# A change to a kernel

A Trainium2 kernel in raw Bass. Each change is traced through the code before it is run; then its result is given, and at the end why.

## The inputs

From the reference program:

~~~python
D_MODEL = 1024
BATCH = 1
SEQ = 512
DEPTH = 2
N_HEADS = 4
HEAD_DIM = D_MODEL // N_HEADS
BLOCK = 128
D_FF = 2816
N_EXPERTS = 8
TOP_K = 2
D_FF_EXPERT = D_FF // 4
PLE_DIM = 256
N_A = DEPTH // 2
N_B = DEPTH - N_A
N_DENSE = (DEPTH + 1) // 2
N_MOE = DEPTH // 2
DEEPNORM_ALPHA = (2.0 * DEPTH) ** 0.25
DEEPNORM_BETA = (8.0 * DEPTH) ** -0.25
FORGET_BIAS_INIT = 2.0
LN_EPS = 1e-5
kernel_name = "yoco_stickbreak_fox_moe_deepnorm"
_drawn_inputs = setup_inputs
def setup_inputs(seed: int = 0) -> dict:
    key = jax.random.key(seed)
    ks = jax.random.split(key, 20)
    d = D_MODEL
    f32 = jnp.float32
    sd = d ** -0.5
    beta = DEEPNORM_BETA
    nrm = lambda k, shape: jax.random.normal(k, shape, f32)
    x = nrm(ks[0], (BATCH, SEQ, d))
    p = nrm(ks[1], (DEPTH, BATCH, SEQ, PLE_DIM))
    qkv_col_scale = jnp.concatenate([jnp.ones((2 * d,), f32), jnp.full((d,), beta, f32)])
    a_w_qkv = nrm(ks[2], (N_A, d, 3 * d)) * sd * qkv_col_scale
    a_w_o = nrm(ks[3], (N_A, d, d)) * sd * beta
    kvf_col_scale = jnp.concatenate([jnp.ones((d,), f32), jnp.full((d,), beta, f32),
                                     jnp.ones((N_HEADS,), f32)])
    kvf_w = nrm(ks[4], (d, 2 * d + N_HEADS)) * sd * kvf_col_scale
    kvf_b_f = FORGET_BIAS_INIT + 0.1 * nrm(ks[5], (N_HEADS,))
    b_w_q = nrm(ks[6], (N_B, d, d)) * sd
    b_w_o = nrm(ks[7], (N_B, d, d)) * sd * beta
    ffn_w_gu = nrm(ks[8], (N_DENSE, d, 2 * D_FF)) * sd
    ffn_w_down = nrm(ks[9], (N_DENSE, D_FF, d)) * (D_FF ** -0.5) * beta
    moe_w_router = nrm(ks[10], (N_MOE, d, N_EXPERTS)) * sd
    moe_w_gu = nrm(ks[11], (N_MOE, N_EXPERTS, d, 2 * D_FF_EXPERT)) * sd
    moe_w_down = nrm(ks[12], (N_MOE, N_EXPERTS, D_FF_EXPERT, d)) * (D_FF_EXPERT ** -0.5) * beta
    ple_w_proj = nrm(ks[13], (DEPTH, PLE_DIM, d)) * (PLE_DIM ** -0.5) * beta
    ple_w_gate = nrm(ks[14], (DEPTH, d, d)) * sd
    ln_g = 1.0 + 0.02 * nrm(ks[15], (DEPTH, 2, d))
    ln_b = 0.02 * nrm(ks[16], (DEPTH, 2, d))
    return {"x": x, "p": p, "a_w_qkv": a_w_qkv, "a_w_o": a_w_o,
            "kvf_w": kvf_w, "kvf_b_f": kvf_b_f, "b_w_q": b_w_q, "b_w_o": b_w_o,
            "ffn_w_gu": ffn_w_gu, "ffn_w_down": ffn_w_down,
            "moe_w_router": moe_w_router, "moe_w_gu": moe_w_gu, "moe_w_down": moe_w_down,
            "ple_w_proj": ple_w_proj, "ple_w_gate": ple_w_gate,
            "ln_g": ln_g, "ln_b": ln_b}
def setup_inputs(seed=0):
    import zlib
    import numpy as np
    out = dict(_drawn_inputs(seed))
    spreads = {}
    factors = {'kvf_b_f': 64.0}
    for name, (base, spread) in spreads.items():
        noise = np.random.default_rng([zlib.crc32(name.encode()), seed]).standard_normal(out[name].shape)
        drawn = base * np.exp(spread * noise) if base else spread * noise
        out[name] = jnp.asarray(drawn.astype(out[name].dtype))
    for name, factor in factors.items():
        out[name] = (out[name] * factor).astype(out[name].dtype)
    return out
~~~

## The kernel

This version passes the check below. Parts that the changes do not touch are left out, as marked.

~~~python
from contextlib import ExitStack
import concourse.bass as bass
from concourse import mybir
F32 = mybir.dt.float32
R32 = mybir.dt.float32r
U32 = mybir.dt.uint32
I32 = mybir.dt.int32
ACT = mybir.ActivationFunctionType
ALU = mybir.AluOpType
AX = mybir.AxisListType
P = 128
SEQ = 512
D = 1024
KD = D // P
TT = SEQ // P
# ... lines 16 to 19 left out
KF = FF // P
NE = 8
FE = 704
FW = 512
FR = FE - FW
KE = -(-FE // P)
# ... lines 26 to 34 left out
RAW = 4
SPLIT = 2
DEEP = 4
CH = 1536
# ... lines 39 to 47 left out
BASE, SIZE, COUNT, NEXT_SIZE = {}, {}, {}, {}
# ... lines 49 to 60 left out
def by_tiles(eng, count, body):
    with eng.If(count < 2):
        body(1)
    with eng.Else():
        with eng.If(count < 3):
            body(2)
        with eng.Else():
            body(4)
def experts(nc, eng):
    return nc.Fori(0, NE, engines=[eng.engine], hint_back_edge=True, head_slot={eng.engine: 0})
# ... lines 71 to 74 left out
def low_count(e, c):
    return L0 + 12 * e + c + 1
def chunk_size(c):
    return (1536, 1536, 1024, 1536, 1536, 1024)[c] if c < 6 else 1536
def rest_bank(t, n):
# ... lines 80 to 85 stand in the diff
    return half * (2 if n <= 2 else 4) + t
def share(t, n):
    return 1 if t < n - 1 else TT - n + 1
DRAINED, _n = {}, 0
for _name in ("q0", "k0", "v0", "o0", "gu", "down", "proj0", "gate0", "q1", "k1", "v1", "o1", "proj1", "turn", "gate1"):
# ... lines 91 to 93 left out
for _name in ("q0", "k0", "gu", "q1", "k1"):
    OUT_HI[_name] = _n
    _n += COUNT[_name]
EARLY = ("q0", "o0", "gu", "gate0", "q1", "o1")
# ... lines 98 to 122 left out
def build(nc, x, p, a_w_qkv, a_w_o, kvf_w, kvf_b_f, b_w_q, b_w_o, ffn_w_gu, ffn_w_down,
          moe_w_router, moe_w_gu, moe_w_down, ple_w_proj, ple_w_gate, ln_g, ln_b, out):
    with ExitStack() as ctx:
        base = (nc.sbuf_base + 63) // 64 * 64
        place = [base]
        def at(name, shape, dt, offset):
            return nc.alloc_sbuf_tensor_at(name, shape, dt, offset=offset)
# ... lines 130 to 136 left out
        def sem(name):
            return ctx.enter_context(nc.semaphore(name))
        x_exact = sb("x_exact", [P, KD, SEQ])
        work0 = place[0]
        x_hi = sb("x_hi", [P, KD, SEQ], R32)
        x_lo = sb("x_lo", [P, KD, SEQ], R32)
        raw = [sb(f"raw{i}", [P, CH]) for i in range(RAW)]
        w_hi = [sb(f"w_hi{i}", [P, CH], R32) for i in range(SPLIT)]
        w_lo = [sb(f"w_lo{i}", [P, CH], R32) for i in range(SPLIT)]
# ... lines 146 to 190 left out
        tiles_f = [sb(f"tiles_f{i}", [P, NE + 1]) for i in range(2)]
        tiles_i = sb("tiles_i", [P, NE + 1], I32)
# ... lines 193 to 195 left out
        G = (place[0] + 63) // 64 * 64
        KB = 1024
# ... lines 198 to 214 left out
        he = at("he", [P, TT, KE * P], F32, G + 16 * KB)
        het_hi = at("het_hi", [P, KE, SEQ], R32, G + 28 * KB)
        het_lo = at("het_lo", [P, KE, SEQ], R32, G + 40 * KB)
        xg = at("xg", [P, TT, D], F32, G + 52 * KB)
        x_rows = at("x_rows", [P, TT, D], F32, G + 68 * KB)
        y_tok = [at(f"y_tok{t}", [P, D], F32, (y_mem if t < 2 else G + 8 * KB) + 4 * t * KB) for t in range(TT)]
# ... lines 221 to 226 left out
        store_i = at("store_i", [P, TT], I32, G + 92 * KB + 640)
# ... lines 228 to 230 left out
        tile_ids = at("tile_ids", [P, SLOT_TILES], F32, G + 43 * KB)
        spare = at("spare", [P, 1], F32, G + 43 * KB + 256)
        logits_e = at("logits_e", [NE, SEQ], F32, G + 94 * KB)
        place_c = at("place_c", [P, SLOT_TILES], F32, G + 93 * KB + 256)
        past = [at(f"past{i}", [P, SLOT_TILES], F32, G + 93 * KB + 512 + 256 * i) for i in range(2)]
        w_hi += [at(f"w_hi{i}", [P, CH], R32, G + (68 + 12 * (i - SPLIT)) * KB) for i in range(SPLIT, DEEP)]
        w_lo += [at(f"w_lo{i}", [P, CH], R32, G + (74 + 12 * (i - SPLIT)) * KB) for i in range(SPLIT, DEEP)]
        g_row = at("g_row", [P, D], F32, G + 52 * KB)
        b_row = at("b_row", [P, D], F32, G + 56 * KB)
        y_one = at("y_one", [P, TT, D], F32, G + 16 * KB)
        y_two = at("y_two", [P, TT, D], F32, G + 32 * KB)
        row_stats = at("row_stats", [P, 5, TT], F32, G + 92 * KB + 672)
        proj_tok = at("proj_tok", [P, TT, D], F32, G)
        x_mem = base
# ... lines 245 to 249 left out
        gate_hi = w_hi + [at(f"gate_hi{i}", [P, 2 * 512], R32, lo_mem + 4 * i * KB) for i in range(RAW)]
        gate_lo = w_lo + [at(f"gate_lo{i}", [P, 2 * 512], R32, raw_mem + 6 * i * KB) for i in range(RAW)]
# ... lines 252 to 264 left out
        WB = [(m + 1) * P for m in range(TT)]
        OB = [sum(WB[:m]) for m in range(TT)]
        bank = [ctx.enter_context(nc.psum_tensor(f"bank{i}", [P, 512], F32)) for i in range(8)]
        x_dram = nc.dram_tensor("x_dram", (SEQ, D), F32, kind="Internal").ap()
        y_dram = nc.dram_tensor("y_dram", (2 * SEQ + P, D), F32, kind="Internal").ap()
# ... lines 270 to 278 left out
        chunk_done = sem("chunk_done")
# ... lines 280 to 350 left out
        split_step = sem("split_step")
        one_hot = sem("one_hot")
        list_done = sem("list_done")
        list_step = sem("list_step")
# ... lines 355 to 360 stand in the diff
        xg_turned = sem("xg_turned")
        xg_hi_ready = sem("xg_hi_ready")
        xg_ready = sem("xg_ready")
        silu_ready = sem("silu_ready")
        he_ready = sem("he_ready")
        he_turned = sem("he_turned")
        het_hi_ready = sem("het_hi_ready")
        het_ready = sem("het_ready")
        banks_out = sem("banks_out")
        rows_stored = sem("rows_stored")
        y_stored = sem("y_stored")
        y_free = sem("y_free")
# ... lines 373 to 402 left out
        def _(sp_eng):
# ... lines 404 to 466 left out
            q0 = BASE["moe"] // RAW
# ... lines 468 to 474 left out
            with experts(nc, sp_eng) as e:
                for c in range(6):
# ... lines 477 to 479 left out
                    src = moe_w_gu[0][bass.ds(e, 1), k0 * P:(k0 + nk) * P, col:col + FW]
# ... lines 481 to 483 left out
                for c in (6, 7):
                    s, raw_at = c % SLOTS, flat(c % SLOTS, 4, 2 * FR)
                    src = moe_w_gu[0][bass.ds(e, 1), (c - 6) * 4 * P:(c - 5) * 4 * P, :]
# ... lines 487 to 491 left out
                for c in range(4):
                    full, r0, col = (3, 2)[c // 2], c // 2 * 3 * P, c % 2 * 512
                    raw_free(e, 8 + c)
                    src = moe_w_down[0][bass.ds(e, 1), r0:r0 + full * P, col:col + 512]
# ... lines 496 to 498 left out
                    if c >= 2:
                        src = moe_w_down[0][bass.ds(e, 1), (KE - 1) * P:FE, col:col + 512]
# ... lines 501 to 517 left out
            sp_eng.wait_ge(y_stored, 16 * TT * NE)
            for t in range(TT):
                if t == 2:
                    sp_eng.wait_ge(x3_turned, 2)
                sp_eng.dma_start(y_one[:, t, :], y_dram[t * P:(t + 1) * P, :]).then_inc(y_first_loaded[t], 16)
                sp_eng.dma_start(y_two[:, t, :], y_dram[SEQ + t * P:SEQ + (t + 1) * P, :]).then_inc(y_loaded[t], 16)
# ... lines 524 to 535 left out
        def _(pool):
# ... lines 537 to 548 left out
            for t, op, fill, mult, step in cuts:
                pool.affine_select(out=t[:, :], in_=t[:, :], pattern=[[step, P]], compare_op=op, fill=fill,
                                   base=0, channel_multiplier=mult).then_inc(built, 1)
# ... lines 552 to 565 left out
            first_count = pool.value_load(tiles_i[0:1, 0:1], min_val=1, max_val=TT)
            pool.wait_ge(list_ready, 1)
            pool.wait_ge(rows_stored, 16 * TT)
            def gather_rows(rows, count_e):
                def body(n):
                    for t in range(n):
                        pool.indirect_dma_start(
                            xg[:, t, :], None, x_dram,
                            bass.IndirectOffsetOnAxis(ap=rows[:, t:t + 1], axis=0)
                        ).then_inc(xg_loaded, 16 * share(t, n))
                by_tiles(pool, count_e, body)
            def gather(e, indexed_to):
                pool.tensor_copy(gather_i[:, :], token_i[:, bass.ds(TT * e, TT)]).then_inc(indexed, 1)
# ... lines 579 to 592 stand in the diff
            gather(1, 1)
            with nc.Fori(0, NE - 1, engines=[pool.engine], hint_back_edge=True, head_slot={pool.engine: 0}) as e:
                pool.wait_ge(xg_turned, TT * e + 2 * TT)
                gather(e + 2, 2 * e + 2)
                store_rows(e, 2 * e + 3)
                pool.wait_ge(y_stored, 16 * TT * e + 16 * TT)
                pool.nop().then_inc(y_free, 1)
            store_rows(NE - 1, 2 * NE)
            pool.wait_ge(y_stored, 16 * TT * NE)
            pool.nop().then_inc(y_free, 1)
        @block.tensor
        def _(pe):
            def mm3(o, s_hi, s_lo, m_hi, m_lo, start, stop):
                pe.matmul(o, s_hi, m_hi, start=start, stop=False, skip_group_check=True)
                pe.matmul(o, s_hi, m_lo, start=False, stop=False, skip_group_check=True)
                return pe.matmul(o, s_lo, m_hi, start=False, stop=stop, skip_group_check=True)
# ... lines 609 to 617 left out
            def tiles(name, m_hi, m_lo, ahead=0, slots=SPLIT, arriving=None, between={}, mixed_before=None):
                def step(q, i, j, last):
                    if arriving is not None and isinstance(i, int) and i == 0 and j < 2:
# ... lines 621 to 625 left out
                        for k in range(KD + LAG):
                            if k in (0, LAG):
                                weights(q, k // LAG)
                            if k < KD:
                                pe.wait_ge(turned_lo if name == "q0" else x_ready, arriving + k + 1)
                            for c, kk in ((0, k), (1, k - LAG)):
                                if 0 <= kk < KD:
# ... lines 633 to 635 left out
                                    if kk == KD - 1:
                                        mm.then_inc(chunk_done, 1)
# ... lines 638 to 654 left out
                    mm.then_inc(chunk_done, 1)
# ... lines 656 to 658 left out
            def value_chunk(l, c):
# ... lines 660 to 662 left out
                for t in range(TT):
                    for k in range(4):
                        w, kk = slice(k * 256, (k + 1) * 256), c % 2 * 4 + k
# ... lines 666 to 670 left out
                mm.then_inc(chunk_done, 1)
# ... lines 672 to 732 left out
            tiles("q0", x_hi, x_lo, arriving=0, between={3: turn_ln})
            tiles("k0", x_hi, x_lo, ahead=1)
            def scores_a(h):
                for g, n in enumerate(reversed(range(TT))):
# ... lines 737 to 745 left out
                    pe.matmul(bank[g][:, 0:P], turn_r[:, :], mask_r[:, :], start=False, stop=True,
                              skip_group_check=True).then_inc(z_done, 1)
# ... lines 748 to 790 left out
            def down_step(q, i, j, last):
# ... lines 792 to 794 left out
                for k in range(KF // 2):
                    w, kk = slice(k * P, (k + 1) * P), j % 2 * (KF // 2) + k
# ... lines 797 to 826 left out
            def scores_b(h):
                pe.wait_ge(sides_ready, h + 1)
                for m in range(TT):
# ... lines 830 to 839 left out
                    pe.matmul(bank[m][:, m * P:WB[m]], turn_r[:, :], mask_r[:, :],
                              start=False, stop=True, skip_group_check=True).then_inc(z2_done, 1)
# ... lines 842 to 892 left out
            for m in range(TT):
                mm = pe.matmul(bank[7][:, (m + 1) * NE:(TT + 1) * NE].rearrange("p (t e) -> p t e", e=NE), ones[:, :],
                               sel_any[:, m:m + 1, :].to_broadcast([P, TT - m, NE]), start=False, stop=m == TT - 1,
                               skip_group_check=True)
# ... lines 897 to 910 left out
            def count(e):
                return pe.value_load(tiles_i[0:1, bass.ds(e, 1)], min_val=1, max_val=TT)
# ... lines 913 to 920 left out
            def turn_x(e, count_e):
                def body(n):
                    pe.wait_ge(first_turned, e + 1)
                    pe.nop().then_inc(xg_turned, share(0, n))
                    for t in range(1, n):
                        if t >= 2:
                            pe.wait_ge(xg_ready, TT * e + t - 1)
# ... lines 928 to 954 stand in the diff
                    pe.wait_ge(he_ready, 8 * e + half * TT + t + 1)
                    for i, k in enumerate(range(KE)[hidden_tiles(half)]):
                        mm = pe.transpose(bank[hidden_bank(half, t, n)][:, i * P:(i + 1) * P],
                                          he[:, t, k * P:(k + 1) * P], ident[:, :])
                    mm.then_inc(he_turned, share(t, n))
            def expert(e):
                here, after = count(e), count(e + 1)
                def body(n):
                    for c in range(8):
                        expert_weights(e, c)
                        if c == 0:
                            pe.wait_ge(xg_ready, TT * e + TT)
                            pe.wait_ge(banks_out, 8 * e + (4 if n <= 2 else 8))
                        if c == 3:
                            pe.wait_ge(banks_out, 8 * e + 8)
# ... lines 970 to 976 stand in the diff
                    expert_weights(e, 8)
                    pe.wait_ge(het_ready, 8 * e + TT)
                    if n > 2:
                        pe.wait_ge(he_ready, 8 * e + 2 * TT)
                    for t in range(n):
                        mm = second_half(t, 0, n)
                    mm.then_inc(chunk_done, 1)
                    turn_hidden(e, 1, n)
                    if n <= 2:
# ... lines 986 to 988 left out
                        mm.then_inc(chunk_done, 1)
                    if n > 2:
                        pe.wait_ge(het_ready, 8 * e + 2 * TT)
                    turn_first(e + 1)
                    pe.wait_ge(het_ready, 8 * e + 2 * TT)
                    turn_x(e + 1, after)
                    for c in range(2 if n <= 2 else 1, 4):
# ... lines 996 to 1000 left out
                        mm.then_inc(chunk_done, 1)
                by_tiles(pe, here, body)
            pe.wait_ge(list_ready, 1)
            def turn_all(n):
                for t in range(n):
# ... lines 1006 to 1010 left out
                    if t == 0:
                        mm.then_inc(first_turned, 1)
                        pe.wait_ge(first_turned, 1)
                        pe.nop().then_inc(xg_turned, share(0, n))
                    else:
                        mm.then_inc(xg_turned, share(t, n))
# ... lines 1017 to 1020 left out
            pe.wait_ge(banks_out, 8 + 8 * NE)
# ... lines 1022 to 1049 left out
        def _(act):
            def split_hi(q, j, n, last64=None):
                act.wait_ge(raw_loaded[j], 16 * (q + 1))
                if not isinstance(q, int) or 4 * q + j >= SPLIT:
                    act.wait_ge(chunk_done, 4 * q + j - 1)
                if last64 is None:
                    act.copy(w_hi[j % 2][:, 0:n], raw[j][:, 0:n]).then_inc(hi_ready, 1)
                else:
                    act.wait_ge(last_loaded[j // 2], last64)
                    act.copy(w_hi[j % 2][:, 0:1024], raw[j][:, 0:1024])
                    act.copy(w_hi[j % 2][0:FE_LAST, 1024:1536], raw[j][0:FE_LAST, 1024:1536]).then_inc(hi_ready, 1)
# ... lines 1061 to 1194 left out
            tiles_hi("q0", q_hi, SCALE)
# ... lines 1196 to 1232 left out
            def gu_step(q, i, j, last):
# ... lines 1234 to 1241 left out
                act.wait_ge(chunk_done, 4 * q + j + 1)
                act.activation(h_tmp[j // 2][:, :], bank[j - 1][:, :], ACT.Silu).then_inc(gated, 1)
                act.wait_ge(hidden, m + 1)
                act.copy(h_hi[:, m, :], h_tmp[j // 2][:, :]).then_inc(out_hi, 2)
# ... lines 1246 to 1263 left out
            def turned_b(h, m):
                act.wait_ge(w_turned, TT * h + m + 1)
                src = bank[m][:, 0:WB[m]].rearrange("p (n t) -> p n t", t=P)
                act.copy(wt[:, 0:m + 1, DT * h, m * P:(m + 1) * P], src).then_inc(wt_hi_ready, 1)
# ... lines 1268 to 1284 left out
            def rows_out(j):
                act.wait_ge(chunk_done, BASE["proj1"] + j + 1)
# ... lines 1287 to 1292 left out
            for t in range(TT):
                act.wait_ge(rows_turned, t + 1)
                act.copy(x_rows[:, t, 0:512], bank[ROW_BANKS[t]][:, :])
                act.copy(x_rows[:, t, 512:1024], bank[ROW_BANKS[t] + 1][:, :]).then_inc(rows_copied, 1)
# ... lines 1297 to 1307 left out
            q0 = BASE["moe"] // RAW
            act.wait_ge(tiles_ready, 1)
            def count(e):
                return act.value_load(tiles_i[0:1, bass.ds(e, 1)], min_val=1, max_val=TT)
            def x_high(e, count_e):
                def body(n):
                    for t in range(n):
                        if t:
# ... lines 1316 to 1324 stand in the diff
                e, c = (e, c) if c < 12 else (e + 1, c - 12)
                j, s = c % DEEP, ring[c % SLOTS]
                act.wait_ge(raw_loaded[c % SLOTS], 16 * slot_loads(e, c))
                act.wait_ge(chunk_done, L0 + 12 * e + c + 1 - DEEP)
                if c in (10, 11):
                    act.wait_ge(last_loaded[c - 10], 16 * e + 16)
                if c in (6, 7):
                    act.wait_ge(rest_loaded[c - 6], 16 * e + 16)
                n = chunk_size(c)
                act.copy(w_hi[j][:, 0:n], s[:, 0:n]).then_inc(hi_ready, 1)
# ... lines 1335 to 1357 stand in the diff
            def second_product(e, count_e):
                def body(n):
                    for c in range(2, 4):
                        deep_hi(e, 8 + c + DEEP - 1)
                        act.wait_ge(chunk_done, 4 * q0 + 12 * e + 8 + c + 1)
# ... lines 1363 to 1370 stand in the diff
                by_tiles(act, count_e, body)
            act.wait_ge(rows_stored, 16 * TT)
            act.wait_ge(chunk_done, 4 * q0)
            deep_hi(0, 1)
            act.activation(x_back[0][:, :], x_rows[:, 0, :], ACT.Copy, scale=ALPHA).then_inc(x_scaled, 1)
            x_high(0, count(0))
            act.wait_ge(x_scaled, 1)
            deep_hi(0, 2)
            act.nop().then_inc(banks_out, 8)
            act.wait_ge(padded, 1)
            act.preload_act_table_set("silu_and_others")
            with experts(nc, act) as e:
                here, after = count(e), count(e + 1)
# ... lines 1384 to 1386 left out
            def gate_high(c):
                s, n = c if c < SLOTS else c - RAW, SIZE["gate1"]
                act.wait_ge(raw_loaded[s], 16 * ((L0 // RAW if s < RAW else 0) + 12 // SLOTS * NE + (1 if c < SLOTS else 2)))
                if c == RAW - 1:
                    act.wait_ge(chunk_done, BASE["gate1"])
                else:
                    act.wait_ge(xg_ready, TT * NE + TT)
                act.copy(gate_hi[c][:, 0:n], ring[s][:, 0:n]).then_inc(hi_ready, 1)
# ... lines 1395 to 1438 left out
        def _(dve):
            def minus(dst, a, b):
                return dve.tensor_tensor(dst, a, b, ALU.subtract)
            def split_lo(q, j, n, last64=False):
                dve.wait_ge(hi_ready, 4 * q + j + 1)
                if last64:
                    minus(w_lo[j % 2][:, 0:1024], raw[j][:, 0:1024], w_hi[j % 2][:, 0:1024].bitcast(F32))
                    minus(w_lo[j % 2][0:FE_LAST, 1024:1536], raw[j][0:FE_LAST, 1024:1536],
                          w_hi[j % 2][0:FE_LAST, 1024:1536].bitcast(F32)).then_inc(lo_ready, 1)
                else:
                    minus(w_lo[j % 2][:, 0:n], raw[j][:, 0:n], w_hi[j % 2][:, 0:n].bitcast(F32)).then_inc(lo_ready, 1)
# ... lines 1450 to 1461 left out
            def low(dst, psum, hi, scale=1.0):
                return dve.scalar_tensor_tensor(out=dst, in0=psum, scalar=scale, in1=hi.bitcast(F32),
                                                op0=ALU.mult, op1=ALU.subtract)
# ... lines 1465 to 1605 left out
            tiles_lo("q0", q_hi, q_lo, SCALE, between={3: copy_ln})
# ... lines 1607 to 1684 left out
            def sides():
# ... lines 1686 to 1692 left out
                low(t_side[32:64, :], c[32:64, :], t_side[32:64, :]).then_inc(side_step, 1)
# ... lines 1694 to 1702 left out
            def weights_b(h, m):
# ... lines 1704 to 1708 left out
                dve.tensor_scalar(z, z, row_inv[:, m:m + 1], None, ALU.mult).then_inc(w_ready, 1)
            def turned_b(h, m):
                dve.wait_ge(wt_hi_ready, TT * h + m + 1)
                src = bank[m][:, 0:WB[m]].rearrange("p (n t) -> p n t", t=P)
                t = slice(m * P, (m + 1) * P)
                low(wt[:, 0:m + 1, DT * h + 1, t], src, wt[:, 0:m + 1, DT * h, t]).then_inc(wt_ready, 1)
# ... lines 1715 to 1756 left out
            dve.tensor_tensor(sel_any[:, 0:TT, :], sel[:, 0, :, :], sel[:, 1, :, :], ALU.add).then_inc(route_step, 1)
            dve.wait_ge(ranked, 1)
            for t in range(TT):
                op = dve.tensor_tensor(slot_all[:, t, :], bank[7][:, t * NE:(t + 1) * NE], lane_slots[:, :], ALU.add)
            op.then_inc(slot_step, 1)
            counts = bank[7][:, TT * NE:(TT + 1) * NE]
            for b in tiles_f:
                dve.memset(b[:, NE:], 1.0)
            dve.tensor_scalar(tiles_f[0][:, 0:NE], counts, float(P), 1.0, ALU.is_gt, ALU.add).then_inc(slot_step, 1)
# ... lines 1766 to 1772 stand in the diff
                dve.tensor_reduce(slot_f[:, c, :], sel[:, c, :, :], AX.X, ALU.add)
            dve.scalar_tensor_tensor(out=tiles_f[0][:, 0:NE], in0=counts, scalar=3.0 * P, in1=tiles_f[1][:, 0:NE],
                                     op0=ALU.is_gt, op1=ALU.add).then_inc(slot_step, 1)
            dve.wait_ge(slot_step, 4)
            dve.tensor_copy(slot_i[:, :, :], slot_f[:, :, :]).then_inc(slots_ready, 1)
            dve.tensor_copy(tiles_i[:, :], tiles_f[0][:, :]).then_inc(tiles_ready, 1)
# ... lines 1779 to 1786 left out
            dve.scalar_tensor_tensor(out=place_d[:, :, :], in0=place_f[:, :, :], scalar=-2.0 * SEQ, in1=part_f[0][:, :, :],
                                     op0=ALU.add, op1=ALU.subtract).then_inc(split_step, 1)
            dve.wait_ge(split_step, 3)
            dve.wait_ge(built, BUILT + 3)
            for c in range(2):
                for t in range(TT):
                    dve.tensor_scalar(tile_hot[:, c, t, :], tile_ids[:, :], part_f[1][:, c, t:t + 1], place_d[:, c, t:t + 1],
                                      ALU.is_equal, ALU.mult)
                    dve.tensor_scalar(lane_hot[:, c, t, :], lane_ids[:, :], part_f[0][:, c, t:t + 1], None, ALU.is_equal
                                      ).then_inc(one_hot, 1)
            def read_list():
                dve.wait_ge(list_done, 1)
                dve.tensor_scalar(place_c[:, :], bank[6][:, 0:SLOT_TILES], spare[:, 0:1], None, ALU.add).then_inc(list_step, 1)
                dve.wait_ge(list_step, 1)
                dve.tensor_copy(place_i[:, :], place_c[:, :])
                for i in range(2):
                    op = dve.tensor_scalar(past[i][:, :], place_c[:, :], float(SEQ * (i + 1)), -float(SEQ), ALU.is_ge, ALU.mult)
                op.then_inc(list_step, 1)
                dve.wait_ge(list_step, 2)
                dve.tensor_tensor(past[0][:, :], past[0][:, :], past[1][:, :], ALU.add).then_inc(list_step, 1)
                dve.wait_ge(list_step, 3)
                dve.tensor_tensor(token_i[:, :], past[0][:, :], place_c[:, :], ALU.add).then_inc(list_ready, 1)
# ... lines 1809 to 1811 left out
            dve.tensor_scalar(g_sum[:, :], g_exp[:, :], 1.0, None, ALU.add).then_inc(gate_step, 1)
            dve.wait_ge(gate_step, 1)
            dve.reciprocal(g_one[:, :], g_sum[:, :]).then_inc(gate_step, 1)
            dve.wait_ge(gate_step, 2)
            dve.tensor_tensor(g_two[:, :], g_exp[:, :], g_one[:, :], ALU.mult).then_inc(gate_step, 1)
            ahead("proj1", q_proj, 3, True)
# ... lines 1818 to 1823 stand in the diff
                return dve.value_load(tiles_i[0:1, bass.ds(e, 1)], min_val=1, max_val=TT)
            def x_low(e, count_e):
                def body(n):
                    for t in range(n):
# ... lines 1828 to 1835 stand in the diff
                e, c = (e, c) if c < 12 else (e + 1, c - 12)
                j, s = c % DEEP, ring[c % SLOTS]
                dve.wait_ge(hi_ready, L0 + 12 * e + c + 1)
                n = chunk_size(c)
                minus(w_lo[j][:, 0:n], s[:, 0:n], w_hi[j][:, 0:n].bitcast(F32)).then_inc(lo_ready, 1)
            def turned_lo_parts(e, half, n):
                for t in range(n):
# ... lines 1843 to 1865 stand in the diff
            deep_lo(0, 1)
            x_low(0, count(0))
            deep_lo(0, 2)
            with experts(nc, dve) as e:
                here, after = count(e), count(e + 1)
# ... lines 1871 to 1880 left out
            def combine(t):
                dve.wait_ge(y_first_loaded[t], 16)
                dve.wait_ge(x_scaled, t + 1)
                dve.scalar_tensor_tensor(out=y_one[:, t, :], in0=y_one[:, t, :], scalar=g_one[:, t:t + 1],
                                         in1=x_back[t][:, :], op0=ALU.mult, op1=ALU.add).then_inc(first_added, 1)
                dve.wait_ge(first_added, t + 1)
                dve.wait_ge(y_loaded[t], 16)
                dve.scalar_tensor_tensor(out=y_two[:, t, :], in0=y_two[:, t, :], scalar=g_two[:, t:t + 1],
                                         in1=y_one[:, t, :], op0=ALU.mult, op1=ALU.add, accum_out=row_stats[:, 0, t:t + 1]
# ... lines 1890 to 1893 left out
            def gain(t):
                dve.wait_ge(centre_ready, t + 1)
                dve.scalar_tensor_tensor(out=y_one[:, t, :], in0=y_two[:, t, :], scalar=row_stats[:, 1, t:t + 1],
                                         in1=g_row[:, :], op0=ALU.add, op1=ALU.mult).then_inc(gained, 1)
            def finish_norm(t):
# ... lines 1899 to 1902 left out
                for h in range(2):
                    f = slice(h * 512, (h + 1) * 512)
                    dve.scalar_tensor_tensor(out=y_two[:, t, f], in0=y_one[:, t, f], scalar=row_stats[:, 4, t:t + 1],
                                             in1=b_row[:, f], op0=ALU.mult, op1=ALU.add).then_inc(x3_ready, 1)
# ... lines 1907 to 1911 left out
            def output(t):
                for h in range(2):
                    f = slice(h * 512, (h + 1) * 512)
                    dve.wait_ge(sig_ready, 2 * t + h + 1)
                    dve.tensor_tensor(y_one[:, t, f], x_back[t][:, f], proj_tok[:, t, f], ALU.mult).then_inc(gate_scaled, 1)
                    dve.wait_ge(gate_scaled, 2 * t + h + 1)
                    dve.tensor_tensor(y_one[:, t, f], y_one[:, t, f], y_two[:, t, f], ALU.add).then_inc(out_ready, 1)
# ... lines 1919 to 1959 left out
~~~

## The check

Each version is built for the chip and then run in the instruction-level simulator with its race detector on. The run must end, and the outputs must be finite and agree with the reference within bounds. A version can fail by a data race, a semaphore race, a deadlock, NaN or inf, wrong values, a read of memory that it has not written, or a refusal by the build. The simulator fills memory that was never written with NaN and refuses most reads of bytes that still belong to an earlier tile.

## Change 1, to the kernel above

~~~diff
--- before.py
+++ after.py
@@ -80,6 +80,9 @@
     return 2 + t if n <= 2 else t
 def hidden_bank(half, t, n):
     return 6 + t if half == 0 and n <= 2 else 4 + t
+HALF = P // 2
+def packed(t, n):
+    return n == 2 and t == 1
 def hidden_tiles(half):
     return slice(0, FW // P) if half == 0 else slice(FW // P, KE)
 def out_bank(half, t, n):
@@ -355,6 +358,11 @@
         list_ready = sem("list_ready")
         indexed = sem("indexed")
         padded = sem("padded")
+        packed_moved = sem("packed_moved")
+        packed_sum = sem("packed_sum")
+        y_evicted = sem("y_evicted")
+        y_added = sem("y_added")
+        y_summed = sem("y_summed")
         rest_loaded = [sem(f"rest_loaded{i}") for i in range(2)]
         xg_loaded = sem("xg_loaded")
         first_turned = sem("first_turned")
@@ -579,14 +587,27 @@
                 pool.wait_ge(indexed, indexed_to)
                 gather_rows(gather_i, pool.value_load(tiles_i[0:1, bass.ds(e, 1)], min_val=1, max_val=TT))
             def store_rows(e, indexed_to):
+                def add_halves(n):
+                    if n == 2:
+                        y = y_tok[1][0:HALF, :]
+                        pool.tensor_tensor(y, y, y_tok[2][0:HALF, :], ALU.add).then_inc(y_added, 1)
+                    else:
+                        pool.nop().then_inc(y_added, 1)
                 def store(n):
                     for t in range(n):
-                        pool.indirect_dma_start(y_dram, bass.IndirectOffsetOnAxis(ap=store_i[:, t:t + 1], axis=0),
-                                                y_tok[t][:, :], None).then_inc(y_stored, 16 * share(t, n))
+                        r = HALF if packed(t, n) else P
+                        pool.indirect_dma_start(y_dram, bass.IndirectOffsetOnAxis(ap=store_i[0:r, t:t + 1], axis=0),
+                                                y_tok[t][0:r, :], None).then_inc(y_stored, 16 * share(t, n))
+                def count():
+                    return pool.value_load(tiles_i[0:1, bass.ds(e, 1)], min_val=1, max_val=TT)
+                pool.wait_ge(banks_out, 8 * e + 16)
+                pool.nop().then_inc(y_evicted, 1)
+                by_tiles(pool, count(), add_halves)
+                pool.wait_ge(y_added, e + 1)
+                pool.nop().then_inc(y_summed, 1)
                 pool.tensor_copy(store_i[:, :], place_i[:, bass.ds(TT * e, TT)]).then_inc(indexed, 1)
                 pool.wait_ge(indexed, indexed_to)
-                pool.wait_ge(banks_out, 8 * e + 16)
-                by_tiles(pool, pool.value_load(tiles_i[0:1, bass.ds(e, 1)], min_val=1, max_val=TT), store)
+                by_tiles(pool, count(), store)
             pool.nop().then_inc(y_free, 1)
             gather_rows(token_i, first_count)
             pool.wait_ge(xg_turned, TT)
@@ -928,27 +949,33 @@
                         turn_tile(t).then_inc(xg_turned, share(t, n))
                 by_tiles(pe, count_e, body)
             q0 = BASE["moe"] // RAW
-            def wide_columns(t, c):
+            def packed_mm(o, s_both, m_hi, m_lo, start, stop):
+                pe.matmul(o, s_both, m_hi, start=start, stop=False, skip_group_check=True)
+                return pe.matmul(o, s_both, m_lo, start=False, stop=stop, skip_group_check=True)
+            def x_columns(o, t, n, kk, c, w):
+                m_hi, m_lo = w_hi[c % DEEP][:, w], w_lo[c % DEEP][:, w]
+                if packed(t, n):
+                    return packed_mm(o, x_hi[:, kk, P:2 * P], m_hi, m_lo, kk == 0, kk == KD - 1)
+                return mm3(o, x_hi[:, kk, t * P:(t + 1) * P], x_lo[:, kk, t * P:(t + 1) * P], m_hi, m_lo,
+                           kk == 0, kk == KD - 1)
+            def wide_columns(t, c, n):
                 for k in range((3, 3, 2)[c % 3]):
-                    w, kk = slice(k * FW, (k + 1) * FW), c % 3 * 3 + k
-                    mm = mm3(bank[c // 3 * 4 + t][:, :], x_hi[:, kk, t * P:(t + 1) * P],
-                             x_lo[:, kk, t * P:(t + 1) * P], w_hi[c % DEEP][:, w], w_lo[c % DEEP][:, w],
-                             kk == 0, kk == KD - 1)
+                    mm = x_columns(bank[c // 3 * 4 + t][:, :], t, n, c % 3 * 3 + k, c, slice(k * FW, (k + 1) * FW))
                 return mm
             def rest_columns(t, c, n):
                 for k in range(4):
-                    w, kk = slice(k * 2 * FR, (k + 1) * 2 * FR), (c - 6) * 4 + k
-                    mm = mm3(bank[rest_bank(t, n)][:, 0:2 * FR], x_hi[:, kk, t * P:(t + 1) * P],
-                             x_lo[:, kk, t * P:(t + 1) * P], w_hi[c % DEEP][:, w], w_lo[c % DEEP][:, w],
-                             kk == 0, kk == KD - 1)
+                    mm = x_columns(bank[rest_bank(t, n)][:, 0:2 * FR], t, n, (c - 6) * 4 + k, c,
+                                   slice(k * 2 * FR, (k + 1) * 2 * FR))
                 return mm
             def second_half(t, c, n):
                 for k in range(3):
                     kk = c // 2 * 3 + k
-                    w = slice(k * 512, (k + 1) * 512)
-                    mm = mm3(bank[out_bank(c % 2, t, n)][:, :], het_hi[:, kk, t * P:(t + 1) * P],
-                             het_lo[:, kk, t * P:(t + 1) * P], w_hi[c][:, w], w_lo[c][:, w],
-                             kk == 0, kk == KE - 1)
+                    o, m_hi, m_lo = bank[out_bank(c % 2, t, n)][:, :], w_hi[c][:, k * 512:(k + 1) * 512], w_lo[c][:, k * 512:(k + 1) * 512]
+                    if packed(t, n):
+                        mm = packed_mm(o, het_hi[:, kk, P:2 * P], m_hi, m_lo, kk == 0, kk == KE - 1)
+                    else:
+                        mm = mm3(o, het_hi[:, kk, t * P:(t + 1) * P], het_lo[:, kk, t * P:(t + 1) * P], m_hi, m_lo,
+                                 kk == 0, kk == KE - 1)
                 return mm
             def turn_hidden(e, half, n):
                 for t in range(n):
@@ -970,7 +997,7 @@
                         if c == 6 and n > 2:
                             pe.wait_ge(silu_ready, 8 * e + TT)
                         for t in range(n):
-                            mm = wide_columns(t, c) if c < 6 else rest_columns(t, c, n)
+                            mm = wide_columns(t, c, n) if c < 6 else rest_columns(t, c, n)
                         mm.then_inc(chunk_done, 1)
                         if c == 6:
                             turn_hidden(e, 0, n)
@@ -1316,9 +1343,10 @@
                             act.wait_ge(xg_turned, TT * e + t + 1)
                         else:
                             act.wait_ge(first_turned, e + 1)
+                        w = HALF if packed(t, n) else P
                         for b in range(2):
-                            op = act.copy(x_hi[:, 4 * b:4 * b + 4, t * P:(t + 1) * P],
-                                                bank[6 - t % 2 * 2 + b][:, :].rearrange("p (k t) -> p k t", t=P))
+                            op = act.copy(x_hi[:, 4 * b:4 * b + 4, t * P:t * P + w],
+                                          bank[6 - t % 2 * 2 + b][:, :].rearrange("p (k t) -> p k t", t=P)[:, :, 0:w])
                         op.then_inc(xg_hi_ready, share(t, n))
                 by_tiles(act, count_e, body)
             def deep_hi(e, c):
@@ -1335,23 +1363,39 @@
             def hidden_hi(e, half, n):
                 for t in range(n):
                     act.wait_ge(he_turned, 8 * e + half * TT + t + 1)
-                    ks = hidden_tiles(half)
-                    act.copy(het_hi[:, ks, t * P:(t + 1) * P],
-                             bank[hidden_bank(half, t, n)][:, 0:len(range(KE)[ks]) * P].rearrange("p (k t) -> p k t", t=P)
-                             ).then_inc(het_hi_ready, share(t, n))
+                    ks, w = hidden_tiles(half), HALF if packed(t, n) else P
+                    src = bank[hidden_bank(half, t, n)][:, 0:len(range(KE)[ks]) * P].rearrange("p (k t) -> p k t", t=P)
+                    act.copy(het_hi[:, ks, t * P:t * P + w], src[:, :, 0:w]).then_inc(het_hi_ready, share(t, n))
             def until_turned(e, count_e):
                 def body(n):
                     for c in range(10):
                         deep_hi(e, c + DEEP - 1)
                         if c == 2:
                             act.wait_ge(chunk_done, 4 * q0 + 12 * e + 3)
+                            if n == 2:
+                                act.copy(he[0:HALF, 2, 0:FW], bank[1][HALF:P, :]).then_inc(packed_moved, 1)
+                            else:
+                                act.nop().then_inc(packed_moved, 3)
                             for t in range(n):
-                                act.activation(he[:, t, 0:FW], bank[t][:, :], ACT.Silu).then_inc(silu_ready, share(t, n))
+                                if packed(t, n):
+                                    act.wait_ge(packed_sum, 3 * e + 1)
+                                    act.activation(he[0:HALF, 1, 0:FW], he[0:HALF, 1, 0:FW], ACT.Silu).then_inc(silu_ready, share(t, n))
+                                else:
+                                    act.activation(he[:, t, 0:FW], bank[t][:, :], ACT.Silu).then_inc(silu_ready, share(t, n))
+                        if c == 5 and n == 2:
+                            act.wait_ge(chunk_done, 4 * q0 + 12 * e + 6)
+                            act.copy(he[0:HALF, 3, 0:FW], bank[5][HALF:P, :]).then_inc(packed_moved, 1)
                         if c == 7:
                             act.wait_ge(chunk_done, 4 * q0 + 12 * e + 8)
+                            if n == 2:
+                                act.copy(he[0:HALF, 2, 0:2 * FR], bank[3][HALF:P, 0:2 * FR]).then_inc(packed_moved, 1)
                             for t in range(n):
-                                act.activation(he[:, t, FW:FE], bank[rest_bank(t, n)][:, 0:FR], ACT.Silu
-                                               ).then_inc(silu_ready, share(t, n))
+                                if packed(t, n):
+                                    act.wait_ge(packed_sum, 3 * e + 3)
+                                    act.activation(he[0:HALF, 1, FW:FE], he[0:HALF, 2, 0:FR], ACT.Silu).then_inc(silu_ready, share(t, n))
+                                else:
+                                    act.activation(he[:, t, FW:FE], bank[rest_bank(t, n)][:, 0:FR], ACT.Silu
+                                                   ).then_inc(silu_ready, share(t, n))
                         if c in (6, 8):
                             hidden_hi(e, c // 8, n)
                 by_tiles(act, count_e, body)
@@ -1363,8 +1407,12 @@
                         if c == 2:
                             act.wait_ge(y_free, e + 1)
                         for t in range(n):
-                            act.copy(y_tok[t][:, c % 2 * 512:(c % 2 + 1) * 512],
-                                     bank[out_bank(c % 2, t, n)][:, :]).then_inc(banks_out, share(t, n))
+                            f, b = slice(c % 2 * 512, (c % 2 + 1) * 512), bank[out_bank(c % 2, t, n)]
+                            if packed(t, n):
+                                act.copy(y_tok[1][0:HALF, f], b[0:HALF, :])
+                                act.copy(y_tok[2][0:HALF, f], b[HALF:P, :]).then_inc(banks_out, share(t, n))
+                            else:
+                                act.copy(y_tok[t][:, f], b[:, :]).then_inc(banks_out, share(t, n))
                     if n > 2:
                         act.wait_ge(y_free, e + 2)
                         act.copy(settled[:, :], eps[:, :])
@@ -1766,7 +1814,7 @@
             dve.wait_ge(slot_step, 2)
             for c in range(2):
                 dve.tensor_tensor(sel[:, c, :, :], sel[:, c, :, :], slot_all[:, :, :], ALU.mult)
-            dve.scalar_tensor_tensor(out=tiles_f[1][:, 0:NE], in0=counts, scalar=2.0 * P, in1=tiles_f[0][:, 0:NE],
+            dve.scalar_tensor_tensor(out=tiles_f[1][:, 0:NE], in0=counts, scalar=1.5 * P, in1=tiles_f[0][:, 0:NE],
                                      op0=ALU.is_gt, op1=ALU.add).then_inc(slot_step, 1)
             dve.wait_ge(slot_step, 3)
             for c in range(2):
@@ -1818,6 +1866,7 @@
             q0 = BASE["moe"] // RAW
             for t in range(TT):
                 dve.memset(he[:, t, FE:], 0.0)
+            dve.memset(he[HALF:P, 1, 0:FE], 0.0)
             dve.wait_ge(rows_copied, TT)
             dve.memset(ring[5][FE_LAST:, chunk_size(5):], 0.0).then_inc(padded, 1)
             def count(e):
@@ -1828,8 +1877,11 @@
                         dve.wait_ge(xg_hi_ready, TT * e + t + 1)
                         for b in range(2):
                             k, s = slice(4 * b, 4 * b + 4), slice(t * P, (t + 1) * P)
-                            op = low(x_lo[:, k, s], bank[6 - t % 2 * 2 + b][:, :].rearrange("p (k t) -> p k t", t=P),
-                                     x_hi[:, k, s])
+                            src = bank[6 - t % 2 * 2 + b][:, :].rearrange("p (k t) -> p k t", t=P)
+                            if packed(t, n):
+                                op = low(x_hi[:, k, P + HALF:2 * P], src[:, :, 0:HALF], x_hi[:, k, P:P + HALF])
+                            else:
+                                op = low(x_lo[:, k, s], src, x_hi[:, k, s])
                         op.then_inc(xg_ready, share(t, n))
                 by_tiles(dve, count_e, body)
             def deep_lo(e, c):
@@ -1843,23 +1895,47 @@
                     k, s = hidden_tiles(half), slice(t * P, (t + 1) * P)
                     dve.wait_ge(het_hi_ready, 8 * e + half * TT + t + 1)
                     src = bank[hidden_bank(half, t, n)][:, 0:len(range(KE)[k]) * P].rearrange("p (k t) -> p k t", t=P)
-                    low(het_lo[:, k, s], src, het_hi[:, k, s]).then_inc(het_ready, share(t, n))
+                    if packed(t, n):
+                        op = low(het_hi[:, k, P + HALF:2 * P], src[:, :, 0:HALF], het_hi[:, k, P:P + HALF])
+                    else:
+                        op = low(het_lo[:, k, s], src, het_hi[:, k, s])
+                    op.then_inc(het_ready, share(t, n))
             def until_turned(e, count_e):
                 def body(n):
                     for c in range(9):
                         deep_lo(e, c + DEEP - 1)
+                        if c == 2:
+                            if n == 2:
+                                dve.wait_ge(packed_moved, 3 * e + 1)
+                                dve.tensor_tensor(he[0:HALF, 1, 0:FW], he[0:HALF, 2, 0:FW], bank[1][0:HALF, :], ALU.add
+                                                  ).then_inc(packed_sum, 1)
+                            else:
+                                dve.nop().then_inc(packed_sum, 3)
                         if c == 5:
                             dve.wait_ge(chunk_done, 4 * q0 + 12 * e + 6)
                             for t in range(n):
-                                o = he[:, t, 0:FW]
+                                if packed(t, n):
+                                    o, up = he[0:HALF, 1, 0:FW], he[0:HALF, 3, 0:FW]
+                                    dve.wait_ge(packed_moved, 3 * e + 2)
+                                    dve.tensor_tensor(up, up, bank[5][0:HALF, :], ALU.add).then_inc(packed_sum, 1)
+                                    dve.wait_ge(packed_sum, 3 * e + 2)
+                                else:
+                                    o, up = he[:, t, 0:FW], bank[4 + t][:, :]
                                 dve.wait_ge(silu_ready, 8 * e + t + 1)
-                                dve.tensor_tensor(o, o, bank[4 + t][:, :], ALU.mult).then_inc(he_ready, share(t, n))
+                                dve.tensor_tensor(o, o, up, ALU.mult).then_inc(he_ready, share(t, n))
                         if c == 7:
                             dve.wait_ge(chunk_done, 4 * q0 + 12 * e + 8)
+                            if n == 2:
+                                both = he[0:HALF, 2, 0:2 * FR]
+                                dve.wait_ge(packed_moved, 3 * e + 3)
+                                dve.tensor_tensor(both, both, bank[3][0:HALF, 0:2 * FR], ALU.add).then_inc(packed_sum, 1)
                             for t in range(n):
-                                o = he[:, t, FW:FE]
+                                if packed(t, n):
+                                    o, up = he[0:HALF, 1, FW:FE], he[0:HALF, 2, FR:2 * FR]
+                                else:
+                                    o, up = he[:, t, FW:FE], bank[rest_bank(t, n)][:, FR:2 * FR]
                                 dve.wait_ge(silu_ready, 8 * e + TT + t + 1)
-                                dve.tensor_tensor(o, o, bank[rest_bank(t, n)][:, FR:2 * FR], ALU.mult).then_inc(he_ready, share(t, n))
+                                dve.tensor_tensor(o, o, up, ALU.mult).then_inc(he_ready, share(t, n))
                         if c in (6, 8):
                             turned_lo_parts(e, c // 8, n)
                 by_tiles(dve, count_e, body)
~~~

### Trace

1. Hunks in the diff's order.
- Helpers: `HALF = 64`, `packed(t, n)` true only for n = 2, t = 1.
- Five new semaphores: `packed_moved`, `packed_sum`, `y_evicted`, `y_added`, `y_summed`.
- Pool `store_rows`: a new add of `y_tok[2][0:64]` into `y_tok[1][0:64]`; the store of tile 1 uses 64 rows.
- PE: `packed_mm`, with hi in stationary columns 0..63 and lo in 64..127; wide, rest and second-half products use it.
- ACT `x_high`, `hidden_hi`: 64 columns for the packed tile.
- ACT `until_turned`: moves of `bank[1]`, `bank[5]`, `bank[3]` partitions 64..127 into `he[0:64, 2 or 3]`.
- ACT `second_product`: packed halves into `y_tok[1]` and `y_tok[2]`.
- DVE: threshold 1.5 * P; a memset of `he[HALF:P, 1, 0:FE]`; `low` into the upper columns of `x_hi` and `het_hi`; adds of the two halves.

2. Threshold. `tiles_f[0]` is 1 + (count > 128), then + (count > 192), then + (count > 384). Counts 129..192 give 2, so `body(2)`; 193 and up give 3 or 4, so `body(4)`. The packed tile therefore holds at most 64 rows, and the 64-row store drops none. This agrees with `by_tiles`.

3. Arithmetic. With stationary `x_hi[:, kk, 128:256]`, output partitions 0..63 hold hi*(w_hi + w_lo) and 64..127 hold lo*(w_hi + w_lo). Their sum includes the old three products plus lo*lo. DVE writes columns 192..255 of `x_hi` after `xg_hi_ready`, and `xg_ready` rises after it, which PE awaits before chunk 0. The R32 output and the bitcast input match those of the old `low` into `x_lo`. Values hold.

4. Could `packed_moved` and `packed_sum` deadlock or be met by the wrong increment? For n = 2, expert e = 0: ACT at c = 2 raises `packed_moved` to 1, DVE waits 1 and raises `packed_sum` to 1, ACT waits 1. At c = 5 ACT raises `packed_moved` to 2, DVE waits 2 and raises `packed_sum` to 2. At c = 7 both reach 3. Other n add 3 in one nop, so expert 1 starts at 3 and waits for 4, which is 3e + 1. DVE's `deep_lo(e, 5)` before its c = 2 add needs ACT's `deep_hi(e, 5)`, issued before the ACT copy. No cycle, and each count has one producing engine.

5. PSUM banks for n = 2. Gate columns are in banks 0, 1; up in 4, 5; rest in 2, 3; hidden in 6, 7 then 4, 5; outputs in 0, 1 then 2, 3. ACT reads `bank[1][HALF:P]` and DVE reads `bank[1][0:HALF]` only after `packed_moved`; the same holds for banks 5 and 3. PE next writes bank 1 in chunk 8, after `het_ready`, which DVE raises after `he_ready` for both tiles. Quadrants and banks are kept apart.

6. Staging in `he`. `he[0:64, 2, 0:512]` is written by ACT at c = 2, read by DVE for `packed_sum` 3e + 1, then rewritten by ACT at c = 7, after ACT has waited 3e + 1. `he[0:64, 3]` is used between `packed_moved` 3e + 2 and `he_ready`. DVE's two SBUF inputs all start at partition 0. Partitions 64..127 of `he[:, 1]` are memset, so the transpose reads defined bytes, and `hidden_hi` drops those columns. This closes within one expert.

7. Pool's add on its own. It waits `banks_out >= 8 * e + 16`; for e = 0 that is the initial 8 plus 4 + 4 from the two output halves (1 + 3 each for n = 2). The unsignalled copy into `y_tok[1]` precedes the signalled copy on ACT, whose queue the Trainium skill's PSUM page calls strict FIFO. Both operands are SBUF, legal for GpSimd, and the DMA follows a wait on `y_added`. The inputs are ready.

8. Who else owns the bytes of `y_tok[2]`? Its address is `G + 8 * KB + 4 * 2 * KB` = G + 16 KB, 4 KB long, to G + 20 KB. `he` starts at `G + 16 * KB`; a tile is KE * 128 * 4 = 6 * 512 = 3072 bytes. So `he[:, 0]` occupies G + 16 to G + 19 KB and `he[:, 1]` starts at G + 19 KB. `y_tok[2]` lies on all of `he` tile 0 and the first 1 KB of tile 1. Before the change `y_tok[2]` was written only for n = 4, and there ACT ends the expert with `if n > 2: act.wait_ge(y_free, e + 2)`, holding it until that expert's stores finished. The change writes `y_tok[2]` for n = 2 as well, and the guard still reads `n > 2`.

9. Is the write into `y_tok[2]` itself early? In `second_product` of expert e, c = 2, `he` of this expert has been turned: ACT's `hidden_hi` for half 1 waited `he_turned`. That direction is ordered.

10. Is Pool's read ordered before the next expert's writes? Take expert e with n = 2, e < 7. ACT's last copy brings `banks_out` to 8e + 16, and Pool may start reading `y_tok[2][0:64]`. ACT's printed path to the next `he` write is `act.wait_ge(chunk_done, 4 * q0 + 12 * e + 3)` for e + 1, then `act.activation(he[:, t, 0:FW], bank[t][:, :], ACT.Silu)` with t = 0, writing G + 16 to G + 18 KB on partitions 0..127. Does `chunk_done` carry Pool's add? PE for e + 1 waits `xg_ready` and `banks_out`. The gather for e + 1 is issued in Pool's previous iteration, before `store_rows(e)`; `banks_out` comes from ACT. Neither follows the add.

11. Could a new semaphore close it? `y_summed` is incremented after the add, but none of the added lines waits on it; being a new name, the unchanged lines cannot either. `y_evicted` has no waiter, and `y_added` is awaited by Pool alone. `y_free` reaches e + 2 only after the store, but ACT waits for that value at c = 2 of `second_product(e + 1)`, after the `he` writes of e + 1. The read by Pool and the write by ACT are unordered.

12. Is n = 2 reached? 512 tokens with two experts each over 8 experts average 128 per expert; a count of 129..192 is likely for at least one of experts 0..6. For e = 7, SP's reload at G + 16 KB waits `y_stored`, which closes that end.

13. Forecast: arithmetic, banks and counts hold, and no earlier failure shows. The fault is the unordered pair on G + 16 KB, Pool's `add_halves` read of `y_tok[2]` against ACT's Silu write of `he` tile 0 for the following expert. Even if timing usually puts the add first, a race detector should report the missing order.

Verdict before the run: it fails with a data race (chance of passing: 6 in 100).

### Result

The version failed with a data race.

~~~text
RaceCondition: Single-core race (core 0)
WRITE(he_131) without proper synchronization with prior op READ(y_tok2_138) which is Pool instruction #37, but this WRITE is only synchronized with Pool instructions through #32.
Prior Instruction I-890 :  PL TensorTensor out=[dt.float32@y_tok1_137_set:[[1024, 64], [1, 1024]]] in=[dt.float32@y_tok1_137_set:[[1024, 64], [1, 1024]], dt.float32@y_tok2_138_set:[[1024, 64], [1, 1024]]] op=AluOpType.add  update:S[y_added]++1
Current Instruction I-7390 : ACT Activation out=[dt.float32@he_131_set:[[3072, 128], [1, 512]]] in=[dt.float32@bank0_set:[[512, 128], [1, 512]], 0, 1, 0] func=ActivationFunctionType.Silu  update:S[silu_ready]+=4
~~~

## Trying a fix

Steps 10 and 11 found it: Pool's add reads `y_tok2_138` as #37, while ACT's Silu into `he_131` is synchronized only through #32. Its `silu_ready` +=4 marks n = 1. ACT must await `y_summed` before that expert's first `he` write, which also covers tile 1.

~~~diff
--- before.py
+++ after.py
@@ -1373,4 +1373,5 @@
                         if c == 2:
                             act.wait_ge(chunk_done, 4 * q0 + 12 * e + 3)
+                            act.wait_ge(y_summed, e)
                             if n == 2:
                                 act.copy(he[0:HALF, 2, 0:FW], bank[1][HALF:P, :]).then_inc(packed_moved, 1)
~~~

Before expert e writes `he`, `y_summed` must count the e earlier adds, each awaited through `y_added`. DVE's packed write follows `packed_moved`, so it inherits the order. Pool's earlier iteration needs only `banks_out` and turns issued before this point, so no cycle appears; expert 0 waits for zero. Left-out lines or another alias hidden by the first race remain the risk, though the printed paths look closed. Chance of passing: 86 in 100.

The patched version passed the check.

The run confirms that ordering ACT's first `he` write of an expert behind `y_summed` removes the race; the patched version was not run on a chip. The patch cures the fault. It orders a little more than it needs: after n = 1 ACT waits too, though Pool adds nothing there, so "the e earlier adds" counts nops as well. After n > 2 the wait adds no order, since ACT has already waited for `y_free` e + 2, which Pool raises after `y_summed` e + 1. "needs only `banks_out` and turns" is false: Pool's path also waits `indexed`, `y_added` and earlier `y_stored`.

## Why change 1 failed

Bytes that two hand-placed tensors share need an order for each pair of accesses of which at least one writes, and the code alone supplies it. In the original, `y_tok[2]` was touched only by `body(4)`, where `if n > 2:` made ACT wait for `y_free` e + 2; the change gave n = 2 no such wait. A chip could be harmed: the Trainium skill's overview calls unsynced concurrent access a real hazard, so Pool could add Silu values.

The trace in hindsight. Steps 8, 10 and 11 decided it and hold: the overlap at G + 16 KB, ACT's path to the next Silu, and a `y_summed` without a waiter. The run settles step 12's likelihood that n = 2 occurs: the add executed. Step 10 relied on printed ACT lines although the loop body after `here, after` is left out; the message confirms the missing order. Step 7 rested the first ACT copy's completion on FIFO order, which by itself orders issue; the patched version keeps that pair of copies, so the simulator accepts it, and a chip is not settled.

To carry over. When a change lets a new case (here n = 2) write a buffer placed by hand over another, compute the byte ranges and check that the wait guarding the old case, here under `if n > 2`, or some other order, also covers the new one.
